# Transformer block: Fourier mixing, latent attention and gated convolutional feed-forward

A Trainium2 kernel in Tile, and a series of changes to it. Each change is traced through the code, then its result is given.

The kernel runs one block over a long (1024) and a short (512) sequence: normalised input projection in three chunks of 512 rows, Fourier mixing, attention, output projection and a gated convolutional feed-forward. Most float32 matmul operands are split, mostly by `split`, into a high and a low F32R part, and products are summed in PSUM; the long sequence's gate and up products and the down products use a Strassen-like combination of quarter blocks, with nearly all left factors of the down products passed through the DRAM tiles `left`. Nearly all SBUF data lives in one tag, `pg`, with 51 page-sized slots, while PSUM uses four one-bank `ps` tiles and two two-bank `ps2` tiles. Semaphores are derived from the traced tile accesses, so the code order of reads and writes and the first-write order of each tag decide correctness. Stores of `left` may be queued by `store_later`; queued stores are issued only by `flush`.

## The inputs

The reference program's inputs, by name, type and shape:

~~~text
x_prompt: float32 [1, 1024, 1024]
x_sample: float32 [1, 512, 1024]
g_pre_mix: float32 [1, 1024]
w_in: float32 [1, 1024, 1056]
g_q: float32 [1, 256]
w_uq: float32 [1, 256, 768]
g_kv: float32 [1, 256]
w_ukv: float32 [1, 256, 1024]
w_fnet: float32 [1, 4, 128, 128]
w_out: float32 [1, 1024, 1024]
g_post_mix: float32 [1, 1024]
g_pre_ffn: float32 [1, 1024]
w_gate: float32 [1, 1024, 2816]
w_up: float32 [1, 1024, 2816]
conv_w: float32 [1, 3, 2816]
conv_b: float32 [1, 2816]
w_down: float32 [1, 2816, 1024]
g_post_ffn: float32 [1, 1024]
~~~

## The kernel

This version passes the check below. Parts that the changes do not touch are left out, as marked.

~~~python
import math
from contextlib import ExitStack
import concourse.bass as bass
import concourse.tile as tile
from concourse import mybir
from concourse.masks import make_identity
from concourse._compat import with_exitstack
F32 = mybir.dt.float32
F32R = mybir.dt.float32r
AF = mybir.ActivationFunctionType
ALU = mybir.AluOpType
AX = mybir.AxisListType
PSUM = bass.MemoryType.PSUM
DRAM = bass.MemoryType.DRAM
P = 128
D = 1024
KT = D // P
S_LONG = 1024
S_SHORT = 512
HEADS = 8
NOPE = 64
ROPE = 32
LORA = 256
GROUPS = 4
D_FF = 2816
NJ = D_FF // P
EPS = 1e-6
ORDER = (7, 0, 1, 2, 3, 4, 5, 6)
ATTN_SCALE = 1.0 / math.sqrt(NOPE + ROPE)
NPG = 51
# ... lines 31 to 42 left out
):
# ... lines 44 to 46 left out
    sb = ctx.enter_context(tc.tile_pool(name="sb", bufs=1))
    psp = ctx.enter_context(tc.tile_pool(name="psp", bufs=1, space=PSUM))
    dr = ctx.enter_context(tc.tile_pool(name="dr", bufs=1, space=DRAM))
    uid = [0]
    def nm(base):
        uid[0] += 1
        return f"{base}_{uid[0]}"
    def pg(shape, dt, base):
        return sb.tile(shape, dt, tag="pg", bufs=NPG, name=nm(base))
    def small(base, n=1, bufs=8):
        return sb.tile([P, n], F32, tag=f"sm_{base}", bufs=bufs, name=nm(base))
    def ps1(base):
        return psp.tile([P, 512], F32, tag="ps", bufs=4, name=nm(base))
    def ps2(base):
        return psp.tile([P, 1024], F32, tag="ps2", bufs=2, name=nm(base))
    def f32(ap):
        return ap.bitcast(F32)
    mm = nc.tensor.matmul
    def load(dst, src):
        nc.sync.dma_start(dst, src)
    def store(dst, src):
        nc.sync.dma_start(dst, src)
    pending = [[], []]
    def store_later(dst, src):
        pending[1].append((dst, src))
    def flush(keep=0):
        pending[0] += pending[1][:0 if keep else len(pending[1])]
        for dst, src in pending[0]:
            store(dst, src)
        pending[:] = [pending[1] if keep else [], []]
    def split(hi, lo, src, lo_eng=None):
        nc.scalar.copy(hi, src)
        (lo_eng or nc.gpsimd).tensor_tensor(out=lo, in0=src, in1=f32(hi), op=ALU.subtract)
    ident = sb.tile([P, P], F32, name="ident")
    make_identity(nc, ident)
    sel = sb.tile([P, P], F32, name="sel")
    mhalf = sb.tile([P, 2], F32, name="mhalf")
    nc.vector.memset(mhalf, -0.5)
    mone = sb.tile([P, 1], F32, name="mone")
    nc.vector.memset(mone, -1.0)
    par = sb.tile([P, P], F32, name="par")
# ... lines 88 to 98 left out
    def finish_params(col, row, rows):
        pt0 = ps1("pt0")
        nc.tensor.transpose(pt0[:, 0:row], rows[0:row, :], ident[0:row, 0:row])
        nc.vector.tensor_copy(par[:, col:col + row], pt0[:, 0:row])
    def param(key, i):
        c = first_row[key] + i
        return par[:, c:c + 1]
    def rstd(ss, n, cols=1):
        v = small("v", cols)
        nc.vector.tensor_scalar(out=v, in0=ss, scalar1=1.0 / n, scalar2=EPS, op0=ALU.mult, op1=ALU.add)
        r = small("r", cols)
        nc.gpsimd.tensor_tensor(out=r, in0=v, in1=mhalf[:, 0:cols], op=ALU.pow)
        return r
    def transposed_split(blocks, col, gcol, base):
        pt = ps1(base)
        for b in range(4):
# ... lines 115 to 119 left out
    def seq(x, y, S, tdft, name):
# ... lines 121 to 124 left out
        q.mixT = dr.tile([D, S], F32, name=f"mixT_{name}")
        q.x1 = dr.tile([S, D], F32, name=f"x1_{name}")
# ... lines 127 to 131 left out
        return q
    def load_x(q, c, blocks=range(4)):
        xs = []
        for b in blocks:
# ... lines 136 to 140 left out
    def norm_x(xs):
        for xb in xs:
            junk = pg([P, D], F32, "junk")
            ss = small("ss")
            nc.scalar.activation(junk, xb, AF.Square, accum_out=ss)
            r = rstd(ss, D)
            nc.vector.tensor_scalar(out=xb, in0=xb, scalar1=r, scalar2=None, op0=ALU.mult)
    def prep_win(w, k, raw, eng):
        hi = pg([P, 1024], F32R, "winh")
        lo = pg([P, 1024], F32R, "winl")
        split(hi, lo, raw, eng)
        w.t.append((hi, lo))
    def load_win(k):
        raw = pg([P, 1024], F32, "winr")
        load(raw[:, 0:512], w_in[k * P:(k + 1) * P, 0:512])
        load(raw[:, 512:1024], w_in[k * P:(k + 1) * P, 544:1056])
        return raw
# ... lines 158 to 174 left out
    def transpose_x1(xs, k):
        return transposed_split(xs, k * P, param("pre", k), "hT")
# ... lines 177 to 185 left out
    def pair_out(wide):
        if wide:
            t = ps2("pc")
            return t[:, 0:512], t[:, 512:1024]
        return ps1("pc"), ps1("pf")
# ... lines 191 to 219 left out
    def key_rope(q, c, w, hT, cs4):
        pk = ps1("pk")
        for k in range(KT):
            mm(pk, w.kr[:, k, :], hT[k][:, 0, :], start=(k == 0), stop=False)
            mm(pk, w.kr[:, k, :], hT[k][:, 1, :], start=False, stop=(k == KT - 1))
        km = pg([P, 512], F32, "km")
        nc.vector.tensor_tensor(out=km, in0=pk, in1=cs4[:, c * 512:(c + 1) * 512], op=ALU.mult)
        return km
    def key_rope_finish(q, c, km):
        if q.kr is None:
            q.kr = pg([P, q.S], F32, "kr")
        pk2 = ps1("pk2")
        mm(pk2, sel, km, start=True, stop=True)
        nc.scalar.copy(q.kr[:, c * 512:(c + 1) * 512], pk2)
    def transpose_c(q, c, cb):
        for t in range(4):
            q.c[t][c] = transposed_split(cb, t * P, param("q", t) if t < 2 else param("kv", t - 2), "cT")
# ... lines 237 to 251 left out
    def fourier_load(q, n):
        raw = pg([P, 2, q.tdft.shape[3]], F32, "tr")
        load(raw, q.tdft[n])
        q.traw[n] = raw
    def fourier_table(q, n, eng=None):
        w = q.tdft.shape[3]
        if 4 * w <= 1024:
            t = pg([P, 2, 2, w], F32R, "th")
            th, tl = t[:, 0], t[:, 1]
        else:
            th = pg([P, 2, w], F32R, "th")
            tl = pg([P, 2, w], F32R, "tl")
        split(th, tl, q.traw[n], eng)
        q.tab[n] = (th, tl)
    def fourier_operand(q, key):
        eh = pg([P, 2, 512], F32R, "eh")
        el = pg([P, 2, 512], F32R, "el")
        split(eh, el, q.fold[key], nc.vector)
        q.ops[key] = (eh, el)
    def fourier_fold(q):
        a, b = q.fold["s", 0], q.fold["s", 1]
        for key, op in (("e", ALU.add), ("o", ALU.subtract)):
            t = q.fold[key] = pg([P, 2, 512], F32, "ff")
            nc.gpsimd.tensor_tensor(out=t, in0=a, in1=b, op=op)
    def fourier_positions(q, g):
        H, Q = q.S // 2, q.S // 4
# ... lines 278 to 280 left out
        py = [ps1("py"), ps1("py")]
        def products(i, cols, terms, first, last):
            o = py[i][:, cols]
            for z, (key, j, n, m, tc) in enumerate(terms):
                (eh, el), (th, tl) = q.ops[key], q.tab[n]
                a = first and z == 0
                mm(o, eh[:, j, gs], th[:, m, tc], start=a, stop=False)
                mm(o, eh[:, j, gs], tl[:, m, tc], start=False, stop=False)
                mm(o, el[:, j, gs], th[:, m, tc], start=False, stop=(last and z == len(terms) - 1))
# ... lines 290 to 309 left out
    def fourier_channels(q, g, w, y):
        S, H, Q = q.S, q.S // 2, q.S // 4
# ... lines 312 to 315 left out
        def product(o, i, yhi, ylo):
            mm(o, w.hi[:, i, gs], yhi, start=True, stop=False)
            mm(o, w.hi[:, i, gs], ylo, start=False, stop=False)
            mm(o, w.lo[:, i, gs], yhi, start=False, stop=True)
# ... lines 320 to 329 left out
        def stt(o, a, b, op):
            nc.vector.scalar_tensor_tensor(out=o, in0=a, scalar=norm, in1=b, op0=ALU.mult, op1=op)
        stt(fT[:, 0:H:2], pu[:, 0:Q], vs[:, 0:Q], ALU.subtract)
        stt(fT[:, 1:H:2], pu[:, Q:H], vs[:, Q:H], ALU.subtract)
# ... lines 334 to 337 left out
    def fourier_steps(q, w):
        y = [None] * GROUPS
        def positions(g):
            y[g] = fourier_positions(q, g)
        def channels(g):
            fourier_channels(q, g, w, y[g])
        steps = [lambda: positions(0)]
        for g in range(GROUPS):
            if g + 1 < GROUPS:
                steps.append(lambda g=g: positions(g + 1))
            steps.append(lambda g=g: channels(g))
        return steps
    def load_attention(ws, w, cols):
        for kt in range(2):
            raw = pg([P, HEADS, cols], F32, "wqkvr")
            load(raw, w[kt * P:(kt + 1) * P, :].rearrange("p (h c) -> p h c", h=HEADS))
            ws.append(raw)
    def load_attention_q(ws):
        for kt in range(2):
            arr = pg([P, HEADS, P], F32, "wqa")
            src = w_uq[kt * P:(kt + 1) * P, :].rearrange("p (h c) -> p h c", h=HEADS)
            for odd in range(2):
                n0, r0 = (0, 64) if odd else (64, 0)
                for to, of, n in ((n0, 0, 64), (r0, 64, 32), (r0 + 32, 80, 16), (r0 + 48, 64, 16)):
                    load(arr[:, odd::2, to:to + n], src[:, odd::2, of:of + n])
            ws.append(arr)
    def prep_attention_kv(w, wkv):
        w.q, w.k, w.v = [], [], []
        for kt in range(2):
            raw = wkv[kt]
            t = pg([P, 2, HEADS, 64], F32R, "wv")
            split(t[:, 0], t[:, 1], raw[:, :, 64:128], nc.vector)
            w.v.append(t.rearrange("p t h c -> p t (h c)"))
            t = pg([P, 2, HEADS, 64], F32R, "wk")
            for d0, s0, n in ((0, ORDER[0], 1), (1, 0, HEADS - 1)):
                split(t[:, 0, d0:d0 + n], t[:, 1, d0:d0 + n], raw[:, s0:s0 + n, 0:64])
            w.k.append(t.rearrange("p t h c -> p t (h c)"))
    def prep_attention_q(w, wq):
        for kt in range(2):
            hi = pg([P, HEADS, P], F32R, "wqh")
            lo = pg([P, HEADS, P], F32R, "wql")
            split(hi, lo, wq[kt])
            w.q.append((hi, lo))
        w.cs = []
        for i in range(2):
            t = pg([P, S_LONG], F32, "cs")
            load(t, t_rope[i])
            w.cs.append(t)
    def attention_values(q, w, blocks=None):
        for b in blocks or range(q.KB):
            c, s = b // 4, slice((b % 4) * P, (b % 4 + 1) * P)
            pv = ps1("pv")
            for kt in range(2):
                ct = q.c[2 + kt][c]
                mm(pv, ct[:, 0, s], w.v[kt][:, 0, :], start=(kt == 0), stop=False)
                mm(pv, ct[:, 0, s], w.v[kt][:, 1, :], start=False, stop=False)
                mm(pv, ct[:, 1, s], w.v[kt][:, 0, :], start=False, stop=(kt == 1))
            t = pg([P, 4, 4, 64], F32R, "vc")
            src = pv.rearrange("p (a b c) -> p a b c", a=4, b=2)
            nc.scalar.copy(t[:, :, 0:4:3, :], src)
            nc.vector.tensor_tensor(out=t[:, :, 1:3, :], in0=src, in1=f32(t[:, :, 0:4:3, :]), op=ALU.subtract)
            q.vc[b] = t.rearrange("p a b c -> p a (b c)")
    def attention_keys(q):
        S, C = q.S, q.C
        for odd in range(2):
            rows = slice(64, P) if odd else slice(0, 64)
            if C == 1:
                t = pg([P, 2, S], F32R, "kt")
                hi, lo = t[:, 0, :], t[:, 1, :]
            else:
                hi, lo = pg([P, S], F32R, "kt"), pg([P, S], F32R, "kt")
            nc.scalar.copy(hi[rows, :], q.kr[rows, :])
            nc.vector.tensor_tensor(out=lo[rows, :], in0=q.kr[rows, :], in1=f32(hi[rows, :]), op=ALU.subtract)
            q.ks.append((hi, lo))
    def project_k(q, w, i):
        for c in range(q.C):
            pk = ps1("pk")
            s0 = i * P
            for kt in range(2):
                ct = q.c[2 + kt][c]
                mm(pk, w.k[kt][:, 0, s0:s0 + P], ct[:, 0, :], start=(kt == 0), stop=False)
                mm(pk, w.k[kt][:, 0, s0:s0 + P], ct[:, 1, :], start=False, stop=False)
                mm(pk, w.k[kt][:, 1, s0:s0 + P], ct[:, 0, :], start=False, stop=(kt == 1))
            cc = slice(c * 512, (c + 1) * 512)
            for odd in (1, 0):
                rows = slice(0, 64) if odd else slice(64, P)
                hi, lo = q.ks[odd]
                nc.scalar.copy(hi[rows, cc], pk[rows, :])
                nc.vector.tensor_tensor(out=lo[rows, cc], in0=pk[rows, :], in1=f32(hi[rows, cc]), op=ALU.subtract)
    def project_q(q, w, h):
        S = q.S
        if q.C == 1:
            t = pg([P, 2, S], F32R, "qh")
            hi, lo = t[:, 0, :], t[:, 1, :]
        else:
            hi, lo = pg([P, S], F32R, "qh"), pg([P, S], F32R, "ql")
        for c in range(q.C):
            pq = ps1("pq")
            for kt in range(2):
                ct = q.c[kt][c]
                wh, wl = w.q[kt]
                mm(pq, wh[:, h, :], ct[:, 0, :], start=(kt == 0), stop=False)
                mm(pq, wh[:, h, :], ct[:, 1, :], start=False, stop=False)
                mm(pq, wl[:, h, :], ct[:, 0, :], start=False, stop=(kt == 1))
            cc = slice(c * 512, (c + 1) * 512)
            t = pg([P, 512], F32, "qt")
            nc.vector.tensor_tensor(out=t, in0=pq, in1=w.cs[h % 2][:, cc], op=ALU.mult)
            split(hi[:, cc], lo[:, cc], t, nc.vector if q.C == 1 else None)
        q.qt[h] = (hi, lo)
    def scores(q, h, c, b, pr):
        S = q.S
        qh, ql = q.qt[h]
        kh, kl = q.ks[h % 2]
        s = slice(c * 512 + b * P, c * 512 + (b + 1) * P)
        sc = ps2("sc")
        halves = [slice(i * 512, (i + 1) * 512) for i in range(q.C)]
        for st, mv, a, z in ((qh, kh, True, False), (qh, kl, False, False), (ql, kh, False, True)):
            for hs in halves:
                mm(sc[:, hs], st[:, s], mv[:, hs], start=a, stop=z)
        mx = small("mx")
        sm = small("sm")
        nc.vector.tensor_reduce(out=mx, in_=sc[:, 0:S], op=ALU.max, axis=AX.X, negate=True)
        nc.scalar.activation(pr, sc[:, 0:S], AF.Exp, bias=mx, scale=1.0, accum_out=sm)
        rs = small("rs")
        nc.gpsimd.tensor_tensor(out=rs, in0=sm, in1=mone, op=ALU.pow)
        nc.gpsimd.tensor_tensor(out=pr, in0=pr, in1=rs.to_broadcast([P, S]), op=ALU.mult)
    def transpose_p(q, prs, kb):
        pt = ps1("pt")
        for b in range(4):
            nc.tensor.transpose(pt[:, b * P:(b + 1) * P], prs[b][:, kb * P:(kb + 1) * P], ident)
        t = pg([P, 2, 512], F32R, "pT")
# ... lines 469 to 471 left out
    def values(q, h, kb, t, pa):
        st = q.vc[kb][:, h // 2, (h % 2) * P:(h % 2 + 1) * P]
        mm(pa, st, t[:, 0, :], start=(kb == 0), stop=False)
        mm(pa, st, t[:, 1, :], start=False, stop=(kb == q.KB - 1))
    def attention_finish(q, h, c, pa):
        rows, other = (slice(64, P), slice(0, 64)) if h % 2 else (slice(0, 64), slice(64, P))
        t = pg([P, 512], F32, "at")
        nc.scalar.copy(t[rows, :], pa[other, :])
        nc.vector.tensor_tensor(out=t[rows, :], in0=pa[rows, :], in1=t[rows, :], op=ALU.add)
        store(q.mixT[h * 64:(h + 1) * 64, c * 512:(c + 1) * 512], t[rows, :])
    def attention(seqs, w, late, hooks):
        units = [(q, h, c) for q in seqs for h in ORDER for c in range(q.C)]
        LAG = 4
        queue = []
        prev = None
        def weigh():
            q, h, c, kb, t, pa = queue.pop(0)
            values(q, h, kb, t, pa)
            if kb == q.KB - 1:
                attention_finish(q, h, c, pa)
# ... lines 492 to 536 left out
    def load_wout(k):
        raw = pg([P, D], F32, "wor")
        load(raw, w_out[k * P:(k + 1) * P, :])
        return raw
    def prep_wout(raw, eng=None):
        hi = pg([P, D], F32R, "woh")
        lo = pg([P, D], F32R, "wol")
        split(hi, lo, raw, eng)
        return hi, lo
    def broadcast_gain(g):
        t = pg([P, D], F32, "gb")
        load(t, g.to_broadcast([P, D]))
        return t
# ... lines 550 to 564 left out
    HALVES = (slice(0, 512), slice(512, 1024))
    def out_product(b, mt, w):
# ... lines 567 to 574 left out
        return pm
    def out_finish(q, c, b, pm, gb):
        t0 = c * 512 + b * P
        xb = pg([P, D], F32, "xb")
# ... lines 579 to 590 left out
        return m
    def out_block(q, c, b, mt, w, gb):
        return out_finish(q, c, b, out_product(b, mt, w), gb)
    def transpose_h2(q, c, hb):
        for k in range(KT):
            q.h2[k][c] = transposed_split(hb, k * P, param("ffn", k), "h2T")
    def tt(eng, o, a, b, op):
        eng.tensor_tensor(out=o, in0=a, in1=b, op=op)
    def combine_left(a11, a12, a21, a22, base, eng):
        s12, s34 = pg([P, 2, 512], F32, base), pg([P, 2, 512], F32, base)
        n = a11.shape[1]
        s = [t[:, i, 0:n] for t in (s12, s34) for i in range(2)]
        tt(eng, s[0], a21, a22, ALU.add)
        tt(eng, s[1], s[0], a11, ALU.subtract)
        tt(eng, s[2], a11, a21, ALU.subtract)
        tt(eng, s[3], a12, s[1], ALU.subtract)
        return s12, s34
    def combine_right(b11, b12, b21, b22, base, eng, eng2=None):
# ... lines 609 to 613 left out
        return t12, t34
    def operand(src, base, eng):
        t = pg([P, 2, 512], F32R, base)
        split(t[:, 0, :], t[:, 1, :], src, eng)
        return t
    NPAIR = NJ // 2
    A11, A12, A22, S1, S2, S3, S4 = range(7)
    left = [dr.tile([7, P, 768], F32, name=f"left_{p}") for p in range(NPAIR)]
    def load_weight(w, j):
        raw = pg([P, KT, P], F32, "wr")
        load(raw, w[:, j * P:(j + 1) * P].rearrange("(k p) c -> p k c", p=P))
        return raw
    def convolve(g, t, j, S):
        nc.scalar.activation(t, g, AF.Identity, scale=param("w1", j), bias=param("cb", j))
        nc.vector.scalar_tensor_tensor(out=t[:, 1:S], in0=g[:, 0:S - 1], scalar=param("w0", j), in1=t[:, 1:S], op0=ALU.mult, op1=ALU.add)
        nc.vector.scalar_tensor_tensor(out=t[:, 0:S - 1], in0=g[:, 1:S], scalar=param("w2", j), in1=t[:, 0:S - 1], op0=ALU.mult, op1=ALU.add)
        nc.scalar.activation(t, t, AF.Gelu_apprx_tanh)
    class ShortGateUp:
        AHEAD = 3
        def __init__(self, q):
# ... lines 634 to 637 left out
            self.pair = None
        def prepare(self, upto):
            while self.done < min(upto, len(self.order)):
                kind, j = key = self.order[self.done]
                raw = load_weight(w_gate if kind == "g" else w_up, j)
                hi = pg([P, KT, P], F32R, "wh")
                lo = pg([P, KT, P], F32R, "wl")
                split(hi, lo, raw, nc.vector if kind == "u" else nc.gpsimd)
                self.ready[key] = (hi, lo)
                self.done += 1
        def product(self, kind, j, o):
            self.prepare(self.order.index((kind, j)) + 1 + self.AHEAD)
            hi, lo = self.ready.pop((kind, j))
            for k in range(KT):
                for st, part in ((hi, 0), (hi, 1), (lo, 0)):
                    mm(o, st[:, k, :], self.q.h2[k][0][:, part, :], start=(k == 0 and st is hi and part == 0), stop=(k == KT - 1 and st is lo))
            return o
        def unit(self, j):
            S = self.q.S
# ... lines 657 to 672 left out
    class LongGateUp:
        def __init__(self, q):
            self.q = q
            self.a = [[None] * 4 for _ in range(7)]
            self.raw, self.w = {}, {}
            self.t = None
        def left(self, kk, hb):
            a = []
            for c in range(2):
                t = pg([P, 2, 512], F32, "ha")
                for i in range(2):
                    k = kk + 4 * i
                    pt = ps1("h2T")
                    for b in range(4):
                        nc.tensor.transpose(pt[:, b * P:(b + 1) * P], hb[c][b][:, k * P:(k + 1) * P], ident)
                    if i:
                        nc.vector.tensor_scalar(out=t[:, i, :], in0=pt, scalar1=param("ffn", k), scalar2=None, op0=ALU.mult)
                    else:
                        nc.scalar.activation(t[:, i, :], pt, AF.Copy, scale=param("ffn", k))
                a.append(t)
            s12, s34 = combine_left(a[0][:, 0, :], a[0][:, 1, :], a[1][:, 0, :], a[1][:, 1, :], "hs", nc.vector)
            self.parts = ((A11, a[0][:, 0, :]), (A12, a[0][:, 1, :]), (A22, a[1][:, 1, :]),
                          (S1, s12[:, 0, :]), (S2, s12[:, 1, :]), (S3, s34[:, 0, :]), (S4, s34[:, 1, :]))
        def left_operands(self, kk, n):
            for i, src in self.parts[n]:
                self.a[i][kk] = operand(src, "hl", nc.vector if i % 2 else nc.gpsimd)
        def fetch(self, j):
            if j < NJ and j not in self.raw:
                self.raw[j] = load_weight(w_gate, j), load_weight(w_up, j)
# ... lines 702 to 716 left out
        def product(self, o, i, w, start, stop):
            for kk in range(4):
                a, s = self.a[i][kk], slice(kk * P, (kk + 1) * P)
                for wp, ap in ((0, 0), (0, 1), (1, 0)):
                    mm(o, w[:, wp, s], a[:, ap, :], start=(start and kk == 0 and wp == 0 and ap == 0), stop=(stop and kk == 3 and wp == 1), skip_group_check=True)
        def unit(self, j, down=None):
            S = self.q.S
# ... lines 724 to 732 left out
            uu = pg([P, S], F32, "uu")
            self.product(x, A11, w["b11"], True, True)
            nc.scalar.copy(m1, x)
            nxt[0]()
            self.product(y, S2, w["t2"], True, True)
            tt(nc.vector, u1, y, m1, ALU.add)
            nxt[1]()
            self.product(x, A12, w["b21"], False, True)
            nc.scalar.copy(g[:, 0:512], x)
            nxt[2]()
            z = ps1("mz")
            self.product(z, S1, w["t1"], True, True)
            nxt[3]()
            self.product(y, S3, w["t3"], False, True)
            u2 = m1
            tt(nc.vector, u2, y, m1, ALU.add)
            tt(nc.vector, uu[:, 512:S], z, u2, ALU.add)
            nxt[4]()
            v = ps1("mv")
            self.product(v, A22, w["t4"], True, True)
            tt(nc.vector, g[:, 512:S], v, u2, ALU.add)
            nxt[5]()
            self.fetch(j + 2)
            if down is not None:
                down.prepare(4)
            self.product(z, S4, w["b22"], False, True)
            nxt[6]()
            if down is not None:
                down.prepare(6)
                down.fetch(8)
            t = pg([P, S], F32, "t")
            convolve(g, t, j, S)
            tt(nc.vector, uu[:, 0:512], z, u1, ALU.add)
            tt(nc.vector, t, uu, t, ALU.mult)
            if j % 2 == 0:
                self.t = t
                return
            p, t1, t2 = j // 2, self.t, t
            s = combine_left(t1[:, 0:512], t2[:, 0:512], t1[:, 512:S], t2[:, 512:S], "sa", nc.vector)
            if down is not None:
                down.raw["aw", 0, p] = s[0][:, 0:1, :]
            o = left[p].rearrange("i p c -> p i c")[:, :, 0:512]
            put = store_later if down is None else nc.scalar.dma_start
            put(o[:, A11, :], t1[:, 0:512])
            put(o[:, A12:A22 + 1, :], t2.rearrange("p (i c) -> p i c", i=2))
            put(o[:, S1:S2 + 1, :], s[0])
            put(o[:, S3:S4 + 1, :], s[1])
    class Down:
        AHEAD = 9
        BLOCKS = (4, 5, 0, 1, 2, 3)
        ORDER = (
            (S1, "t1", True), (S2, "t2", True), (A22, "t4", True), (A11, (0, 0), True), (A12, (1, 0), False), (S3, "t3", True), (S4, (1, 1), True),
        )
        def __init__(self, short, long):
            self.rows = [(long, b * P, 512 + b * P) for b in range(4)] + [(short, b * P, 256 + b * P) for b in range(2)]
            self.keys = [(n, p) for n in range(7) for p in range(NPAIR)]
            self.done = self.fetched = 0
            self.raw, self.ready, self.comb = {}, {}, {}
        def fetch(self, upto):
            while self.fetched < min(upto, len(self.keys)):
                n, p = key = self.keys[self.fetched]
                i, what, _ = self.ORDER[n]
                if p % 2 == 0 and ("aw", n, p) not in self.raw:
                    self.raw["aw", n, p] = self.left(i, range(p, min(p + 2, NPAIR)), slice(0, 512), "raw")
                if p % 4 == 0:
                    self.raw["an", n, p] = self.left(i, range(p, min(p + 4, NPAIR)), slice(512, 768), "ran")
                rows = w_down[2 * p * P:(2 * p + 2) * P, :].rearrange("(i p) c -> p i c", p=P)
                if what == "t1":
                    t = pg([P, 2, 512], F32, "rb")
                    load(t, rows[:, 0, :].rearrange("p (h c) -> p h c", h=2))
                elif what == "t3":
                    t = pg([P, 2, 512], F32, "rb")
                    load(t, rows[:, :, 512:1024])
                else:
                    j, h = what if not isinstance(what, str) else (1, 1 if what == "t2" else 0)
                    t = pg([P, 512], F32, "rb")
                    load(t, rows[:, j, h * 512:(h + 1) * 512])
                self.raw["b", n, p] = t
                self.fetched += 1
        def left(self, i, ps, cols, base):
            ra = pg([P, len(ps), cols.stop - cols.start], F32, base)
            for z, p in enumerate(ps):
                load(ra[:, z, :], left[p][i, :, cols])
            return ra
        def both(self, ra, base):
            hi, lo = (pg(list(ra.shape), F32R, base) for _ in range(2))
            split(hi, lo, ra, nc.vector)
            return hi, lo
        def right(self, n, p, what):
            rb = self.raw.pop(("b", n, p))
            if not isinstance(what, str):
                return rb
            if what == "t3":
                tt(nc.vector, rb[:, 1, :], rb[:, 1, :], rb[:, 0, :], ALU.subtract)
                return rb[:, 1, :]
            if what == "t1" and p % 2 == 0:
                self.comb[p // 2] = pg([P, 2, 512], F32, "tc")
            t = self.comb[p // 2][:, p % 2, :]
            if what == "t1":
                tt(nc.vector, t, rb[:, 1, :], rb[:, 0, :], ALU.subtract)
            else:
                tt(nc.vector, t, rb, t, ALU.subtract)
            return t
        def prepare(self, upto):
            self.fetch(upto)
            while self.done < min(upto, len(self.keys)):
                n, p = self.keys[self.done]
                if p % 2 == 0:
                    self.wide = self.both(self.raw.pop(("aw", n, p)), "aw")
                if p % 4 == 0:
                    self.narrow = self.both(self.raw.pop(("an", n, p)), "an")
                w = operand(self.right(n, p, self.ORDER[n][1]), "bw", nc.gpsimd)
                self.ready[n, p] = ([t[:, p % 2, :] for t in self.wide], [t[:, p % 4, :] for t in self.narrow], w)
                self.done += 1
        def products(self, o, b, ops, start, stop):
            wide, narrow, w = ops
            (ah, al), s = (wide, b) if b < 4 else (narrow, b - 4)
            s = slice(s * P, (s + 1) * P)
            for st, wp in ((ah, 0), (ah, 1), (al, 0)):
                mm(o, st[:, s], w[:, wp, :], start=(start and st is ah and wp == 0), stop=(stop and st is al), skip_group_check=True)
        def banks(self):
            wide = ps2("po2")
            return [ps1("po") for _ in range(4)] + [wide[:, 0:512], wide[:, 512:1024]]
        def halves(self, base):
            t = [pg([P, 2, 512], F32, base) for _ in range(3)]
            return [t[b // 2][:, b % 2, :] for b in range(6)]
        def run(self):
            self.junk = pg([P, D], F32, "junk")
            last = 6
            blocks = self.BLOCKS
            for n in range(last):
                if self.ORDER[n][2]:
                    bk = self.banks()
                for p in range(NPAIR):
                    at = n * NPAIR + p
                    self.fetch(at + 3 + self.AHEAD)
                    self.prepare(at + 1 + min(self.AHEAD, 6 + 2 * at))
                    ops = self.ready.pop((n, p))
                    for b in range(6):
                        self.products(bk[b], b, ops, self.ORDER[n][2] and p == 0, p == NPAIR - 1)
                    flush()
                    if n == 5 and p % 2 == 0:
                        self.start_first(c11[p // 2], ss[p // 2])
                if n == 0:
                    m5 = self.halves("m5")
                    for b in range(6):
                        nc.scalar.copy(m5[b], bk[b])
                elif n == 1:
                    u1 = self.halves("u1")
                    for b in range(6):
                        nc.scalar.copy(u1[b], bk[b])
                elif n == 2:
                    m4 = self.halves("m4")
                    for b in range(6):
                        nc.scalar.copy(m4[b], bk[b])
                elif n == 3:
                    for b in range(6):
                        tt(nc.vector, u1[b], bk[b], u1[b], ALU.add)
                    for b in range(6):
                        for m in (m4, m5):
                            tt(nc.gpsimd, m[b], u1[b], m[b], ALU.add)
                elif n == 4:
                    self.gb = broadcast_gain(g_post_ffn)
                    c11, ss = self.halves("c11"), [small("ssd", 2) for _ in range(6)]
                    for b in range(6):
                        nc.scalar.copy(c11[b], bk[b])
                elif n == 5:
                    c2 = {}
                    for b in blocks:
                        c2[b] = pg([P, 2, 512], F32, "c2")
                        for i, m in enumerate((m4, m5)):
                            tt(nc.vector, c2[b][:, i, :], bk[b], m[b], ALU.add)
            self.prepare(len(self.keys))
            bk = self.banks()
            flush()
            xb = self.residual(blocks[0], 1)
            for i, b in enumerate(blocks):
                nxt = self.residual(blocks[i + 1], 1) if i < 5 else None
                for p in range(NPAIR):
                    self.products(bk[b], b, self.ready[last, p], p == 0, p == NPAIR - 1)
                    if i < 3 and p in (2, 7):
                        k = blocks[2 * i + p // 7]
                        self.finish_second(k, c2[k])
                self.finish_first(b, bk[b], m5[b], c11[b], ss[b], xb)
                xb = nxt
        def residual(self, b, i):
            q, t0 = self.rows[b][0], self.rows[b][i]
            xb = pg([P, D], F32, "x1")
            load(xb, q.x1[t0:t0 + P, :])
            return xb
        def finish_second(self, b, c):
            q, _, t0 = self.rows[b]
            c = c.rearrange("p i c -> p (i c)")
            xb = self.residual(b, 2)
            ss = small("ss")
            nc.scalar.activation(self.junk, c, AF.Square, accum_out=ss)
            tt(nc.gpsimd, c, c, self.gb, ALU.mult)
            r = rstd(ss, D)
            nc.vector.scalar_tensor_tensor(out=xb, in0=c, scalar=r, in1=xb, op0=ALU.mult, op1=ALU.add)
            store(q.y[t0:t0 + P, :], xb)
        def start_first(self, c, ss):
            nc.scalar.activation(self.junk[:, 0:512], c, AF.Square, accum_out=ss[:, 0:1])
            tt(nc.gpsimd, c, c, self.gb[:, 0:512], ALU.mult)
        def finish_first(self, b, po, u, c11, ss, xb):
            q, t0, _ = self.rows[b]
            c = pg([P, 512], F32, "c12")
            tt(nc.vector, c, po, u, ALU.add)
            nc.scalar.activation(self.junk[:, 0:512], c, AF.Square, accum_out=ss[:, 1:2])
            sa = small("ss")
            tt(nc.vector, sa, ss[:, 0:1], ss[:, 1:2], ALU.add)
            r = rstd(sa, D)
            tt(nc.vector if b in self.BLOCKS[-2:] else nc.gpsimd, c, c, self.gb[:, 512:1024], ALU.mult)
            for h, hs in ((c11, HALVES[0]), (c, HALVES[1])):
                nc.vector.scalar_tensor_tensor(out=xb[:, hs], in0=h, scalar=r, in1=xb[:, hs], op0=ALU.mult, op1=ALU.add)
                store(q.y[t0:t0 + P, hs], xb[:, hs])
    short = seq(x_sample, y_sample, S_SHORT, t_dft_s, "s")
    long = seq(x_prompt, y_prompt, S_LONG, t_dft_l, "l")
    chunks = [(short, 0), (long, 0), (long, 1)]
    win = Ctx()
    win.t = []
    xs, raws = [], []
    for b in range(4):
        xs += load_x(*chunks[0], (b,))
        if b == 0:
            pre = load_params(0, [(("pre",), g_pre_mix[0], KT)])
        raws.append(load_win(b))
    raws += [load_win(k) for k in range(4, KT)]
    hT = [pg([P, 2, 512], F32R, "hT") for _ in range(KT)]
# ... lines 961 to 969 left out
    in_products(win, hT, (0,), first[0:1], (1,))
    prep_win(win, 2, raws[2], nc.gpsimd)
    for k in range(2):
        transpose_blocks(xs, k, (1,), hT[k])
        in_products(win, hT, (1,), first[1:2], (k,))
    for k in range(2, KT):
        transpose_blocks(xs, k, (0, 1), hT[k])
        if k + 1 < KT:
            prep_win(win, k + 1, raws[k + 1], nc.gpsimd if k % 2 else nc.vector)
        in_products(win, hT, (0, 1), first, (k,))
        if k in (2, 3):
# ... lines 981 to 984 left out
    prep_win_kr(win)
    load(sel, t_sel)
    rest = load_params(KT, [
        (("ffn",), g_pre_ffn[0], KT), (("q",), g_q[0], 2), (("kv",), g_kv[0], 2),
        (("w0", "w1", "w2"), conv_w.rearrange("i f -> (i f)"), 3 * NJ), (("cb",), conv_b[0], NJ),
    ])
    cs4 = pg([P, S_LONG], F32, "cs4")
    load(cs4, t_rope[2])
    prev = None
    fs = []
    def between0():
        wf.append(prep_fourier())
        for n in range(2):
            fourier_load(short, n)
            fourier_table(short, n, nc.vector if n % 2 else nc.gpsimd)
        for key in "sd":
            fourier_operand(short, (key, 0))
        fs.extend(fourier_steps(short, wf[0]))
    def between1():
        for f in fs[:3]:
            f()
    def between2():
        for f in fs[3:7]:
            f()
        for n in (0, 2):
            fourier_load(long, n)
    def between3():
        fourier_fold(long)
        fs[7]()
    wf, wkvr, wqr = [], [], []
    wa = Ctx()
    between = [between0, between1, between2, between3]
    for i, (q, c) in enumerate(chunks):
        if i + 1 < len(chunks):
            xs = load_x(*chunks[i + 1])
        cb = Blocks()
        blocks = [0, 1, 2, 3]
        if i == 0:
            for b, o in enumerate(first):
                in_finish(q, c, b, o, cb)
            blocks = [2, 3]
        for b in blocks:
            o = pair_out(not (i == 0 and b == 2))
            in_products(win, hT, (b,), (o,))
            if b == 3 and i + 1 < len(chunks):
                nxt = [transpose_x1(xs, k) for k in range(2)]
            in_finish(q, c, b, o, cb)
            if b == 0 and i == 1:
                finish_params(*rest)
            if b == 0 and prev is not None:
                key_rope_finish(prev[0], prev[1], prev[3])
                transpose_c(*prev[:3])
                if i == 1:
                    attention_keys(short)
            if b == 2 and i + 1 < len(chunks):
                norm_x(xs)
            if i == 1 and b == 0:
                load_attention(wkvr, w_ukv, NOPE + 64)
            if i == 1 and b == 1:
                prep_attention_kv(wa, wkvr)
            if i == 2:
                between[b]()
        cur = hT
        if i + 1 < len(chunks):
            hT = nxt + [transpose_x1(xs, k) for k in range(2, KT)]
        else:
            transpose_c(q, c, cb)
        km = key_rope(q, c, win, cur, cs4)
        prev = (q, c, cb, km)
    fourier_load(long, 1)
    load_attention_q(wqr)
    fourier_table(long, 0)
    fourier_operand(long, ("d", 0))
    fourier_table(long, 2)
    for key in "eo":
        fourier_operand(long, key)
    attention_values(short, wa)
    key_rope_finish(prev[0], prev[1], prev[3])
    fourier_table(long, 1)
    fourier_operand(long, ("d", 1))
    for i, f in enumerate(fourier_steps(long, wf[0])):
        f()
        if i == 1:
            prep_attention_q(wa, wqr)
    project_k(short, wa, 0)
    project_q(short, wa, ORDER[0])
    gb1 = broadcast_gain(g_post_mix)
    wo = []
    hooks = {}
    def at(unit, f):
        hooks.setdefault(unit, []).append(f)
    box = {}
    raws = {}
    def wload(k):
        raws[k] = load_wout(k)
    def wsplit(k):
        wo.append(prep_wout(raws[k], nc.vector if k % 2 else nc.gpsimd))
    for k, load_at, split_at in (
        (0, (5, 0, 0), (5, 1, 2)), (1, (5, 1, 0), (6, 0, 2)), (2, (6, 1, 2), (7, 0, 0)), (3, (6, 1, 2), (7, 0, 1)),
        (4, (6, 1, 3), (7, 0, 2)), (5, (7, 0, 0), (7, 0, 3)), (6, (7, 0, 1), (7, 1, 0)), (7, (7, 0, 2), (7, 1, 1)),
    ):
        at(("l", *load_at), lambda k=k: wload(k))
        at(("l", *split_at), lambda k=k: wsplit(k))
    for b in range(8):
        at(("s", b // 2, 0, b % 2 * 2), lambda b=b: attention_values(long, wa, (b,)))
    at(("l", 7, 1, 0), lambda: box.update(mr=mix_load(short, 0), mt=[]))
    at(("l", 7, 1, 3), lambda: box["mt"].extend(mix_operands(box["mr"][0:2])))
    gu_short, gu_long = ShortGateUp(short), LongGateUp(long)
    def mix_short():
        mt = box["mt"]
        mt += mix_operands(box["mr"][2:4])
        hb = box["hb"] = []
        for b in range(3):
            hb.append(out_block(short, 0, b, mt, wo, gb1))
            if b == 1:
                gu_short.prepare(2)
        return lambda: hb.append(out_block(short, 0, 3, mt, wo, gb1))
    attention((short, long), wa, mix_short, hooks)
    short.h2 = [[None] for _ in range(KT)]
    transpose_h2(short, 0, box["hb"])
# ... lines 1105 to 1107 left out
    steps[2] = [lambda: box.update(mt=mix_operands(box["mr"]))]
    def blocks(c, bs):
        for b in bs:
            hb[c].append(out_block(long, c, b, box["mt"], wo, gb1))
    def last_block():
        raws = mix_load(long, 1)
        pm = out_product(3, box["mt"], wo)
        box["mt"] = mix_operands(raws)
        hb[0].append(out_finish(long, 0, 3, pm, gb1))
# ... lines 1117 to 1134 left out
def _tables():
# ... lines 1136 to 1153 left out
    for S in (S_LONG, S_SHORT):
        H, Q = S // 2, S // 4
# ... lines 1156 to 1169 left out
_INS = ['x_prompt', 'x_sample', 'g_pre_mix', 'w_in', 'g_q', 'w_uq', 'g_kv', 'w_ukv', 'w_fnet', 'w_out',
        'g_post_mix', 'g_pre_ffn', 'w_gate', 'w_up', 'conv_w', 'conv_b', 'w_down', 'g_post_ffn']
_TABLES = ['t_rope', 't_sel', 't_dft', 't_dft_l', 't_dft_s']
_OUTS = [((1, S_LONG, D), 'float32'), ((1, S_SHORT, D), 'float32')]
def kernel(**inputs):
# ... lines 1175 to 1182 left out
    for name, a in feeds:
        arrays[f"in_{name}_dram"] = a
        args.append(nc.dram_tensor(f"in_{name}_dram", a.shape, _mybir.dt.from_np(a.dtype), kind="ExternalInput").ap())
    for i, (shape, dtype) in enumerate(_OUTS):
        dt = _mybir.dt.from_np(_np.dtype(dtype))
        args.append(nc.dram_tensor(f"out_{i}_dram", shape, dt, kind="ExternalOutput").ap())
# ... lines 1189 to 1193 left out
~~~

## The check

Each version is built for the chip and then run in the instruction-level simulator with its race detector on. The run must end, and the outputs must be finite and agree with the reference within bounds. A version can fail by a data race (a PSUM bank conflict among them), a semaphore race, a deadlock, NaN or inf, wrong values, a read of memory that it has not written, or a refusal by the build. The simulator fills memory that was never written with NaN and refuses most reads of bytes that still belong to an earlier tile. Tile gives a tile its slot at its first write; tiles of one tag take their slots in the order in which the code first writes them, while other ready work may be reordered; a deadlock over slots is found when the kernel is built.

## Change 1, to the kernel above

~~~diff
--- before.py
+++ after.py
@@ -352,15 +352,6 @@
             raw = pg([P, HEADS, cols], F32, "wqkvr")
             load(raw, w[kt * P:(kt + 1) * P, :].rearrange("p (h c) -> p h c", h=HEADS))
             ws.append(raw)
-    def load_attention_q(ws):
-        for kt in range(2):
-            arr = pg([P, HEADS, P], F32, "wqa")
-            src = w_uq[kt * P:(kt + 1) * P, :].rearrange("p (h c) -> p h c", h=HEADS)
-            for odd in range(2):
-                n0, r0 = (0, 64) if odd else (64, 0)
-                for to, of, n in ((n0, 0, 64), (r0, 64, 32), (r0 + 32, 80, 16), (r0 + 48, 64, 16)):
-                    load(arr[:, odd::2, to:to + n], src[:, odd::2, of:of + n])
-            ws.append(arr)
     def prep_attention_kv(w, wkv):
         w.q, w.k, w.v = [], [], []
         for kt in range(2):
@@ -374,11 +365,22 @@
             w.k.append(t.rearrange("p t h c -> p t (h c)"))
     def prep_attention_q(w, wq):
         for kt in range(2):
+            raw = wq[kt]
+            arr = pg([P, HEADS, P], F32, "wqa")
+            for odd in range(2):
+                src = raw[:, odd::2, :]
+                dst = arr[:, odd::2, :]
+                n0, r0 = (0, 64) if odd else (64, 0)
+                nc.vector.tensor_copy(dst[:, :, n0:n0 + 64], src[:, :, 0:64])
+                nc.vector.tensor_copy(dst[:, :, r0:r0 + 32], src[:, :, 64:96])
+                nc.vector.tensor_copy(dst[:, :, r0 + 32:r0 + 48], src[:, :, 80:96])
+                nc.vector.tensor_copy(dst[:, :, r0 + 48:r0 + 64], src[:, :, 64:80])
             hi = pg([P, HEADS, P], F32R, "wqh")
             lo = pg([P, HEADS, P], F32R, "wql")
-            split(hi, lo, wq[kt])
+            split(hi, lo, arr)
             w.q.append((hi, lo))
         w.cs = []
+    def load_rope(w):
         for i in range(2):
             t = pg([P, S_LONG], F32, "cs")
             load(t, t_rope[i])
@@ -940,8 +942,8 @@
             nc.scalar.activation(self.junk[:, 0:512], c, AF.Square, accum_out=ss[:, 1:2])
             sa = small("ss")
             tt(nc.vector, sa, ss[:, 0:1], ss[:, 1:2], ALU.add)
+            tt(nc.vector if b in self.BLOCKS[-2:] else nc.gpsimd, c, c, self.gb[:, 512:1024], ALU.mult)
             r = rstd(sa, D)
-            tt(nc.vector if b in self.BLOCKS[-2:] else nc.gpsimd, c, c, self.gb[:, 512:1024], ALU.mult)
             for h, hs in ((c11, HALVES[0]), (c, HALVES[1])):
                 nc.vector.scalar_tensor_tensor(out=xb[:, hs], in0=h, scalar=r, in1=xb[:, hs], op0=ALU.mult, op1=ALU.add)
                 store(q.y[t0:t0 + P, hs], xb[:, hs])
@@ -1011,6 +1013,7 @@
     def between3():
         fourier_fold(long)
         fs[7]()
+        fourier_table(long, 0)
     wf, wkvr, wqr = [], [], []
     wa = Ctx()
     between = [between0, between1, between2, between3]
@@ -1034,14 +1037,16 @@
             if b == 0 and prev is not None:
                 key_rope_finish(prev[0], prev[1], prev[3])
                 transpose_c(*prev[:3])
-                if i == 1:
-                    attention_keys(short)
             if b == 2 and i + 1 < len(chunks):
                 norm_x(xs)
             if i == 1 and b == 0:
                 load_attention(wkvr, w_ukv, NOPE + 64)
             if i == 1 and b == 1:
                 prep_attention_kv(wa, wkvr)
+            if i == 1 and b == 1:
+                load_attention(wqr, w_uq, NOPE + ROPE)
+            if i == 1 and b == 2:
+                prep_attention_q(wa, wqr)
             if i == 2:
                 between[b]()
         cur = hT
@@ -1052,8 +1057,6 @@
         km = key_rope(q, c, win, cur, cs4)
         prev = (q, c, cb, km)
     fourier_load(long, 1)
-    load_attention_q(wqr)
-    fourier_table(long, 0)
     fourier_operand(long, ("d", 0))
     fourier_table(long, 2)
     for key in "eo":
@@ -1065,7 +1068,8 @@
     for i, f in enumerate(fourier_steps(long, wf[0])):
         f()
         if i == 1:
-            prep_attention_q(wa, wqr)
+            load_rope(wa)
+            attention_keys(short)
     project_k(short, wa, 0)
     project_q(short, wa, ORDER[0])
     gb1 = broadcast_gain(g_post_mix)
~~~

The change loads `w_uq` contiguously, permutes it by vector copies in `prep_attention_q`, runs that during the second chunk, moves `attention_keys(short)`, the rope load and a Fourier table, and reorders the gain multiply. Two things are to be checked: whether the `pg` slots suffice for `wqr`, `w.q` and all other live tiles in first-write order, and whether the copies into `arr` reproduce the columns the replaced DMAs wrote.

`pg` has 51 slots of 4 KiB, 204 KiB of the roughly 208 KiB per partition that the Trainium skill's SBUF page calls usable, so page-sized tiles live nowhere else. At `hT = nxt + [...]` with `i == 1` these are live: `winh`/`winl` 16, `w.kr` and `cs4` 2, old `hT` 8, `nxt` 2, `xs` 4, short `cT` 4, `wk`/`wv` 4, `q.kr` 1, `cb` 2, the short folds 2, the chunk's Fourier half (4 x 512 columns) 2, and now `wqh`/`wql` 4. The sum is 51.

The `hT` tile of `k = 2` finds no slot, so its `ps` tile is never read out. The tiles of `k = 2` to `5` fill the four `ps` slots and `k = 6` waits. `xs` needs the transposes of `k = 6, 7`; the old `hT` needs `key_rope`, whose `pk` is a later `ps` tile; all other holders are read last in chunk 2 or after the loop. The circle is closed.

The copies move the same 64, 32, 16 and 16 columns as the removed DMAs, so `arr` is right.

Verdict: it deadlocks.

Result: the version deadlocked.

~~~text
DeadlockException: Deadlock detected!
Tile hT_207_1059 (needed by I-1060, InstActivation from kernel.py::117) is waiting for a slot of tag 'pg' of pool 'sb' (bufs=51); all of that tag's slots are held by cT_151_750, cT_153_758, cT_155_766, cT_157_774, cn_142_726, cn_171_909, cs4_78_398, fd_98_491, fs_97_490, hT_117_580, hT_119_588, hT_124_607, hT_126_615, hT_128_623, hT_130_631, hT_132_639, hT_134_647, hT_200_1033, hT_202_1041, kr_148_741, krw_76_384, winh_29_144, winh_36_166, winh_39_180, winh_44_209, winh_51_238, winh_58_267, winh_63_298, winh_68_329, winl_30_145, winl_37_167, winl_40_181, winl_45_210, winl_52_239, winl_59_268,  [cut]
[cut]
~~~

## Change 2, to the kernel above

~~~diff
--- before.py
+++ after.py
@@ -352,15 +352,6 @@
             raw = pg([P, HEADS, cols], F32, "wqkvr")
             load(raw, w[kt * P:(kt + 1) * P, :].rearrange("p (h c) -> p h c", h=HEADS))
             ws.append(raw)
-    def load_attention_q(ws):
-        for kt in range(2):
-            arr = pg([P, HEADS, P], F32, "wqa")
-            src = w_uq[kt * P:(kt + 1) * P, :].rearrange("p (h c) -> p h c", h=HEADS)
-            for odd in range(2):
-                n0, r0 = (0, 64) if odd else (64, 0)
-                for to, of, n in ((n0, 0, 64), (r0, 64, 32), (r0 + 32, 80, 16), (r0 + 48, 64, 16)):
-                    load(arr[:, odd::2, to:to + n], src[:, odd::2, of:of + n])
-            ws.append(arr)
     def prep_attention_kv(w, wkv):
         w.q, w.k, w.v = [], [], []
         for kt in range(2):
@@ -374,9 +365,19 @@
             w.k.append(t.rearrange("p t h c -> p t (h c)"))
     def prep_attention_q(w, wq):
         for kt in range(2):
+            raw = wq[kt]
+            arr = pg([P, HEADS, P], F32, "wqa")
+            for odd in range(2):
+                src = raw[:, odd::2, :]
+                dst = arr[:, odd::2, :]
+                n0, r0 = (0, 64) if odd else (64, 0)
+                nc.vector.tensor_copy(dst[:, :, n0:n0 + 64], src[:, :, 0:64])
+                nc.vector.tensor_copy(dst[:, :, r0:r0 + 32], src[:, :, 64:96])
+                nc.vector.tensor_copy(dst[:, :, r0 + 32:r0 + 48], src[:, :, 80:96])
+                nc.vector.tensor_copy(dst[:, :, r0 + 48:r0 + 64], src[:, :, 64:80])
             hi = pg([P, HEADS, P], F32R, "wqh")
             lo = pg([P, HEADS, P], F32R, "wql")
-            split(hi, lo, wq[kt])
+            split(hi, lo, arr)
             w.q.append((hi, lo))
         w.cs = []
         for i in range(2):
@@ -940,8 +941,8 @@
             nc.scalar.activation(self.junk[:, 0:512], c, AF.Square, accum_out=ss[:, 1:2])
             sa = small("ss")
             tt(nc.vector, sa, ss[:, 0:1], ss[:, 1:2], ALU.add)
+            tt(nc.vector if b in self.BLOCKS[-2:] else nc.gpsimd, c, c, self.gb[:, 512:1024], ALU.mult)
             r = rstd(sa, D)
-            tt(nc.vector if b in self.BLOCKS[-2:] else nc.gpsimd, c, c, self.gb[:, 512:1024], ALU.mult)
             for h, hs in ((c11, HALVES[0]), (c, HALVES[1])):
                 nc.vector.scalar_tensor_tensor(out=xb[:, hs], in0=h, scalar=r, in1=xb[:, hs], op0=ALU.mult, op1=ALU.add)
                 store(q.y[t0:t0 + P, hs], xb[:, hs])
@@ -1001,6 +1002,7 @@
             fourier_operand(short, (key, 0))
         fs.extend(fourier_steps(short, wf[0]))
     def between1():
+        load_attention(wkvr, w_ukv, NOPE + 64)
         for f in fs[:3]:
             f()
     def between2():
@@ -1009,6 +1011,7 @@
         for n in (0, 2):
             fourier_load(long, n)
     def between3():
+        prep_attention_kv(wa, wkvr)
         fourier_fold(long)
         fs[7]()
     wf, wkvr, wqr = [], [], []
@@ -1034,14 +1037,8 @@
             if b == 0 and prev is not None:
                 key_rope_finish(prev[0], prev[1], prev[3])
                 transpose_c(*prev[:3])
-                if i == 1:
-                    attention_keys(short)
             if b == 2 and i + 1 < len(chunks):
                 norm_x(xs)
-            if i == 1 and b == 0:
-                load_attention(wkvr, w_ukv, NOPE + 64)
-            if i == 1 and b == 1:
-                prep_attention_kv(wa, wkvr)
             if i == 2:
                 between[b]()
         cur = hT
@@ -1052,7 +1049,7 @@
         km = key_rope(q, c, win, cur, cs4)
         prev = (q, c, cb, km)
     fourier_load(long, 1)
-    load_attention_q(wqr)
+    load_attention(wqr, w_uq, NOPE + ROPE)
     fourier_table(long, 0)
     fourier_operand(long, ("d", 0))
     fourier_table(long, 2)
@@ -1066,6 +1063,7 @@
         f()
         if i == 1:
             prep_attention_q(wa, wqr)
+            attention_keys(short)
     project_k(short, wa, 0)
     project_q(short, wa, ORDER[0])
     gb1 = broadcast_gain(g_post_mix)
~~~

The change permutes `w_uq` by vector copies after a contiguous load, moves the key-value weight load and preparation into `between1` and `between3`, delays `attention_keys(short)`, and reorders the gain multiply. Two things are to be checked: whether the `pg` slots cover `wkvr`, `w.k`, `w.v` and the Fourier tiles in first-write order, and whether the copies fill every column of `arr` that the `split` reads.

The kernel above holds `wk`, `wv` (4 slots) and the short `kt` tiles (2) from chunk 1 on, six in all. Here the loop holds `q.kr` (1) and, from `between1`, `wkvr` (2). In `between3` each `kt` pass writes one `wv` and one `wk`, and its splits release that raw tile: 1 + 2 + 2 = 5, then 1 + 1 + 4 = 6. The loop never exceeds the six.

After the loop the tightest new point is the second `kt` tile of `attention_keys(short)`, with the short `kr` still live: `cT` 12, `wk`/`wv` 4, `w.q` 4, `w.cs` 2, `kr` 2, `kt` 2, `wf` 2, long tables 6, long operands 8, `vc` 4, `y` of two groups 4. That is 50 of 51.

Each `odd` pass fills 64 + 32 + 16 + 16 = 128 columns of four heads, so all 1024 columns of `arr` precede the `split`, from the source columns that the removed DMAs used. The gain multiply of `c` still follows `AF.Square` in the trace, and `rstd` reads `sa` and the constant `mhalf`, not `c`.

Verdict: it passes the check.

Result: the version passed the check.

## Change 3, to the kernel above

~~~diff
--- before.py
+++ after.py
@@ -940,8 +940,8 @@
             nc.scalar.activation(self.junk[:, 0:512], c, AF.Square, accum_out=ss[:, 1:2])
             sa = small("ss")
             tt(nc.vector, sa, ss[:, 0:1], ss[:, 1:2], ALU.add)
+            tt(nc.vector if b in self.BLOCKS[-2:] else nc.gpsimd, c, c, self.gb[:, 512:1024], ALU.mult)
             r = rstd(sa, D)
-            tt(nc.vector if b in self.BLOCKS[-2:] else nc.gpsimd, c, c, self.gb[:, 512:1024], ALU.mult)
             for h, hs in ((c11, HALVES[0]), (c, HALVES[1])):
                 nc.vector.scalar_tensor_tensor(out=xb[:, hs], in0=h, scalar=r, in1=xb[:, hs], op0=ALU.mult, op1=ALU.add)
                 store(q.y[t0:t0 + P, hs], xb[:, hs])
@@ -1008,6 +1008,7 @@
             f()
         for n in (0, 2):
             fourier_load(long, n)
+        load_attention_q(wqr)
     def between3():
         fourier_fold(long)
         fs[7]()
@@ -1052,7 +1053,6 @@
         km = key_rope(q, c, win, cur, cs4)
         prev = (q, c, cb, km)
     fourier_load(long, 1)
-    load_attention_q(wqr)
     fourier_table(long, 0)
     fourier_operand(long, ("d", 0))
     fourier_table(long, 2)
~~~

The change moves `load_attention_q(wqr)` from after the chunk loop into `between2`, and places the gain multiply in `finish_first` before `rstd`. Two things are to be checked: whether the `pg` slots suffice, in first-write order, with both `wqa` tiles held from `between2` until `prep_attention_q`, and whether the in-place multiply of `c` still follows the `AF.Square` read that fills `ss`.

The two `wqa` tiles are first written at the end of `between2`, with `i == 2`, `b == 2`. If `pg` is full there, they wait for `winh`/`winl`, whose last reader is `in_products(win, hT, (b,), (o,))` at `b == 3`. That call writes a `ps2` tile and reads only existing `hT` and `win` tiles; its `ps2` slot comes from `in_finish` of `b == 1`, which precedes `between2`. It needs no later `pg` slot, so 16 slots come free.

From there to `fourier_load(long, 1)` the live tiles are at most `hT` 8, `w.kr` and `cs4` 2, `cT` 12, `wk`/`wv` 4, `kt` 2, long `kr` 1, `cb` 2, `wf` 2, long folds 4, `e`/`o` 2, raw tables 3, `wqa` 2, `km` 1: 45, with six left for `channels(3)` and block temporaries. Beyond it the held set equals the kernel's above.

In `finish_first`, `AF.Square` reads `c` before the multiply in the trace, so the overwrite waits for that read. `rstd` reads `sa` and the constant `mhalf`, not `c`, and both `scalar_tensor_tensor` calls still come after the multiply and `r`.

Verdict: it passes the check.

Result: the version passed the check.
